# Two-layer transformer trunk with mixed attention and product-key expert layers

A Trainium2 kernel in raw Bass, and a series of changes to it. Each change is traced through the code, then its result is given.

The kernel is written for separate engine queues, and every cross-engine order comes from semaphores. Sync streams weight chunks into the slots of `raw`, ACT rounds each into `w_hi`, DVE puts the remainder in `w_lo`, and PE multiplies both against the turned activations in `h_hi` and `h_lo`, or in the "v" segment against the gated values in `g_hi` and `g_lo`. `hi_done`, `lo_done`, `chunk_used` and `pair_out` carry each chunk and each PSUM pair round this pipeline. Each of the two layers runs an input projection, attention units, an output projection added to `xs`, and an expert stage that selects with top-16 lists and one-hot matmuls. Many scratch buffers are views of the single buffer `act`, reused from phase to phase.

## The inputs

The reference program's inputs, by name, type and shape:

~~~text
x: float32 [1, 256, 1024]
norm_mix: float32 [2, 1024]
norm_ffn: float32 [2, 1024]
norm_final: float32 [1024]
ab_w_in: float32 [1, 1024, 3080]
ab_f_bias: float32 [1, 8]
ab_lambda: float32 [1, 4, 64]
ab_subln: float32 [1, 128]
ab_w_out: float32 [1, 1024, 1024]
c_w_in: float32 [1, 1024, 1536]
c_sinks: float32 [1, 16]
c_w_out: float32 [1, 1024, 1024]
peer_w_q: float32 [2, 1024, 2048]
peer_sub_keys: float32 [2, 8, 2, 128, 128]
peer_u: float32 [2, 16384, 1024]
peer_v: float32 [2, 16384, 1024]
~~~

## The kernel

This version passes the check below. Parts that the changes do not touch are left out, as marked.

~~~python
from contextlib import ExitStack
import concourse.bass as bass
import numpy as np
from concourse import mybir
F32 = mybir.dt.float32
F32R = mybir.dt.float32r
BF16 = mybir.dt.bfloat16
U32 = mybir.dt.uint32
ALU = mybir.AluOpType
ACT = mybir.ActivationFunctionType
AX_X = mybir.AxisListType.X
P = 128
D = 1024
C = D // P
T = 256
TT = T // P
DEPTH = 2
CHUNK = 64
HD = 64
ROT = HD // 4
THETA = 500000.0
EPS = 1e-6
FOX_HEADS = 8
DIFF_HEADS = 4
LAM_INIT = 0.2
SWA_HEADS = 16
PEER_HEADS = 8
HC = 2 * PEER_HEADS
KEYS = 128
TOPK = 16
NEG = -1e30
REPLACED = -3e38
AB_BLOCKS, C_BLOCKS, OUT_BLOCKS, PQ_BLOCKS = 24, 12, 8, HC
SEGMENTS = [("in", AB_BLOCKS), ("out", OUT_BLOCKS), ("pq", PQ_BLOCKS), ("u", KEYS), ("v", KEYS)]
START = {}
# ... lines 36 to 40 left out
CHUNKS = _at
RAW = 4
AHEAD = 2
HALF = KEYS // 2
TOK = 4
TURNS = HALF // RAW
CF = {}
# ... lines 48 to 52 left out
CF_COLS = _at
CB = {}
# ... lines 55 to 58 left out
CB_COLS = _at
def float_constants():
    c = np.zeros((P, CF_COLS), np.float32)
    c[:, CF["ident"]] = np.eye(P)
    c[:, CF["iota"]] = np.arange(P)
    inv = (1.0 / (np.float32(THETA) ** (np.arange(0, ROT, 2, dtype=np.float32) / np.float32(ROT)))).astype(np.float32)
    angle = (np.arange(T, dtype=np.float32)[:, None] * inv[None, :]).astype(np.float32)
    for name, f in (("cos", np.cos), ("sin", np.sin)):
        c[:, CF[name]] = f(angle).astype(np.float32).reshape(TT, P, ROT // 2).transpose(1, 0, 2).reshape(P, -1)
    c[0:8, CF["mv_scale"]] = -8.0
    c[32:40, CF["mv_add"]] = 1.0
    for h in range(FOX_HEADS):
        c[h, CF["st_add"].start + h] = 1.0
        c[32 + h, CF["st_scale"].start + h] = 8.0
    return c
def mask_constants():
    c = np.zeros((P, CB_COLS), np.float32)
    q, k = np.arange(P)[:, None], np.arange(T)[None, :]
    c[:, CB["ident"]] = np.eye(P)
    c[:, CB["fox0"]] = np.where(k[:, :P] <= q, 0, NEG)
    c[:, CB["fox1"]] = np.where(k <= q + P, 0, NEG)
    c[:, CB["chunk0"]] = np.where(k[:, :P] // CHUNK <= q // CHUNK, 0, NEG)
    c[:, CB["chunk1"]] = np.where(k // CHUNK <= (q + P) // CHUNK, 0, NEG)
    away = (q + P) // CHUNK - k // CHUNK
    c[:, CB["swa1"]] = np.where((away >= 0) & (away <= 1), 0, NEG)
    return c
def attention_units(l):
    if l == 0:
        out = [("fox", 0, range(4)), ("fox", 0, range(4, 8))]
        out += [("fox", 1, range(h, h + 2)) for h in range(0, 8, 2)]
        out += [("diff", 0, range(h, h + 2)) for h in (0, 2)]
        out += [("diff", 1, range(h, h + 1)) for h in range(DIFF_HEADS)]
        return out
    out = [("swa", 0, range(h, h + 4)) for h in range(0, SWA_HEADS, 4)]
    return out + [("swa", 1, range(h, h + 2)) for h in range(0, SWA_HEADS, 2)]
UNITS = [attention_units(0), attention_units(1)]
def trunk(nc, x, gains, gain_final, consts, masks, w_ab, w_f, f_bias, lam_vecs, subln, w_ab_out, w_c, sinks,
          w_c_out, w_pq, keys_t, u_t, v_e, out):
    with ExitStack() as ctx:
        def sb(name, shape, dt=F32):
            return ctx.enter_context(nc.sbuf_tensor(name, shape, dt))
        def psum(name, shape, dt=F32):
            return ctx.enter_context(nc.psum_tensor(name, shape, dt))
        def sem(name):
            return ctx.enter_context(nc.semaphore(name))
# ... lines 104 to 115 left out
        cf = sb("cf", [P, CF_COLS])
        cb = sb("cb", [P, CB_COLS], BF16)
        gain = sb("gain", [P, 2 * DEPTH, C])
        sink = sb("sink", [P, SWA_HEADS])
# ... lines 120 to 131 left out
        def scratch(at, *shape, dt=F32):
            size = int(np.prod(shape))
            v = act[:, at:at + size]
            if dt != F32:
                v = v.bitcast(dt)
            names = "abcd"[:len(shape)]
            if len(shape) > 1:
                v = v.rearrange(f"p ({' '.join(names)}) -> p {' '.join(names)}",
                                **{n: s for n, s in zip(names[1:], shape[1:])})
            return v
# ... lines 142 to 154 left out
        fa = scratch(14848, T)
        fe = scratch(15104, T)
        fl = scratch(15360, T)
        wf_s = scratch(8192 - D, C, P)
        station_f = scratch(4096, FOX_HEADS, T)
        vd_n = scratch(6144, TT, 512)
        H2 = HALF * T
        k_pad = scratch(H2, 2, 8, T)
        v_n = scratch(H2 + 4096, TT, 512)
        qk_n = scratch(H2 + 5120, TT, 20 * HD)
        q_t = scratch(H2 + 7680, 8, T)
        fox_q = scratch(H2 + 9728, 4, T)
        ex = scratch(H2 + 10752, 2, 512)
        pr = scratch(H2 + 11776, 2, 256)
        p_t = scratch(H2 + 12288, 2, 512)
        rope_c = scratch(H2 + 13312, 20, 2, ROT // 2)
        rope_s = scratch(H2 + 13632, 20, 2, ROT // 2)
        dsq = scratch(H2 + 13952, TT, DIFF_HEADS, P)
        sc = scratch(H2, TT, HC, KEYS)
        sc2 = scratch(H2 + 4096, 2, KEYS)
        cand = scratch(H2 + 4352, 2, TOPK, TOPK)
        cand2 = scratch(H2 + 4864, 2, TOPK * TOPK)
        sv = scratch(H2 + 5376, TT, HC, TOPK)
        si = scratch(H2 + 5888, TT, HC, TOPK, dt=U32)
        sif = scratch(H2 + 6400, TT, HC, TOPK)
        tv = scratch(H2 + 6912, TT, P)
        tp = scratch(H2 + 7168, TT, P, dt=U32)
        ab_u = scratch(H2 + 7424, 2, TT * P, dt=U32)
        ab_f = scratch(H2 + 7936, 2, TT, P)
        tsum = scratch(H2 + 8448, TT * PEER_HEADS)
        pk = scratch(H2 + 8512, 3, TT, P)
        eq = scratch(H2 + 9280, P, TOPK)
        ps_a = psum("ps_a", [P, 2, 512])
        ps_o = psum("ps_o", [P, 4, 512])
        ps_s = psum("ps_s", [P, 2, 512])
        ident = cf[:, CF["ident"]]
        iota = cf[:, CF["iota"]]
        ident_b = cb[:, CB["ident"]]
        raw_full = [sem(f"raw_full{s}") for s in range(RAW)]
        hi_done = sem("hi_done")
        lo_done = sem("lo_done")
        chunk_used = sem("chunk_used")
        pair_out = sem("pair_out")
        loads = sem("loads")
        keys_in = sem("keys_in")
        late_in = sem("late_in")
        zeroed = sem("zeroed")
        x_in = sem("x_in")
        x_new = sem("x_new")
        sq_done = sem("sq_done")
        ms_ready = sem("ms_ready")
        root_done = sem("root_done")
        y_ready = sem("y_ready")
        turned = sem("turned")
        hf_ready = sem("hf_ready")
        h_hi_done = sem("h_hi_done")
        h_ready = sem("h_ready")
        f_done = sem("f_done")
        f_abs = sem("f_abs")
        f_exp = sem("f_exp")
        f_ln = sem("f_ln")
        f_ready = sem("f_ready")
        lam_ready = sem("lam_ready")
        lam_exp = sem("lam_exp")
# ... lines 219 to 245 left out
        N_LOADS = 6
        norm_of = {("in", l): 2 * l for l in range(DEPTH)} | {("pq", l): 2 * l + 1 for l in range(DEPTH)}
        turn_of = {(s, l): 3 * l + k for l in range(DEPTH) for k, s in enumerate(("in", "out", "pq"))}
        def pair_index(l, seg, k=0):
            return (START[seg, l] - l * KEYS + k) // 2
        def ps_block(k):
            return ps_a[:, k % 4 // 2, (k % 2) * T:(k % 2 + 1) * T]
        block = ctx.enter_context(nc.Block())
        @block.sync
        def _(sp):
            for tt in range(TT):
                sp.dma_start(xs[:, tt, :], x[tt * P:(tt + 1) * P, :]).then_inc(x_in, 16)
            def load(n, src):
                if not isinstance(n, int) or n >= RAW:
                    sp.wait_ge(lo_done, n - RAW + 1)
                sp.dma_start(raw[:, slot, :], src).then_inc(raw_full[slot], 16)
            for l in range(DEPTH):
                for seg, w in (("in", w_c if l else w_ab), ("out", w_c_out if l else w_ab_out), ("pq", w_pq[l])):
                    for k in range(w.shape[0]):
                        slot = k % RAW
                        load(START[seg, l] + k, w[k])
                for seg, w in (("u", u_t[l]), ("v", v_e[l])):
                    with sp.Fori(0, KEYS // RAW) as turn:
                        for slot in range(RAW):
                            load(turn * RAW + START[seg, l] + slot, w[bass.ds(turn * RAW + slot, 1)].rearrange("a p n -> (a p) n"))
            for tt in range(TT):
                sp.wait_ge(y_out, tt + 1)
                sp.dma_start(out[tt * P:(tt + 1) * P, :], y[:, tt, :]).then_inc(stored, 16)
            sp.wait_ge(stored, 16 * TT)
        @block.gpsimd
        def _(pool):
            pool.memset(wf_s, 0.0).then_inc(zeroed, 1)
            pool.memset(bias_f[:], 0.0).then_inc(zeroed, 1)
            pool.memset(ones, 1.0).then_inc(zeroed, 1)
            pool.dma_start(cf[:], consts).then_inc(loads, 16)
            pool.dma_start(cb[:], masks).then_inc(loads, 16)
            pool.dma_start(gain[:], gains).then_inc(loads, 16)
            pool.dma_start(sink[:], sinks.partition_broadcast(P)).then_inc(loads, 16)
            pool.dma_start(lam_s, lam_vecs.partition_broadcast(P)).then_inc(loads, 16)
            pool.dma_start(sub_g, subln.partition_broadcast(P)).then_inc(loads, 16)
            pool.dma_start(keys, keys_t[0]).then_inc(keys_in, 16)
            pool.memset(k_pad, 0.0).then_inc(zeroed, 1)
            pool.wait_ge(zeroed, 4)
            for r in (0, 32):
                pool.dma_start(wf_s[:, :, r:r + FOX_HEADS], w_f).then_inc(late_in, 16)
                pool.dma_start(bias_f[r:r + FOX_HEADS, :], f_bias).then_inc(late_in, 16)
            pool.memset(newton[:], 0.0).then_inc(hots_used, 2)
            pool.memset(root[:], 0.0).then_inc(gated, 2)
            pool.wait_ge(x_new, 8)
            pool.dma_start(keys, keys_t[1]).then_inc(keys_in, 16)
            pool.memset(k_pad, 0.0).then_inc(zeroed, 1)
            pool.wait_ge(x_new, 16)
            pool.dma_start(g_fin, gain_final.partition_broadcast(P)).then_inc(late_in, 16)
        @block.scalar
        def _(sc_e):
            steps = [0]
            def link(ins):
                steps[0] += 1
                ins.then_inc(act_step, 1)
                sc_e.wait_ge(act_step, steps[0])
            def split_hi(n, slot, waits_used=True):
                if isinstance(n, int):
                    if n >= CHUNKS:
                        return
                    sc_e.wait_ge(raw_full[slot % RAW], 16 * (n // RAW + 1))
                if waits_used:
                    sc_e.wait_ge(chunk_used, n - AHEAD + 1)
                sc_e.activation(w_hi[:, slot % AHEAD, :], raw[:, slot % RAW, :], ACT.Copy).then_inc(hi_done, 1)
            def norm_squares(k):
                if k:
                    sc_e.wait_ge(x_new, 4 * k)
                else:
                    sc_e.wait_ge(x_in, 16 * TT)
                for tt in range(TT):
                    sc_e.activation(y[:, tt, :], xs[:, tt, :], ACT.Square, accum_out=rstd[:, tt:tt + 1]).then_inc(sq_done, 1)
                sc_e.wait_ge(ms_ready, MS_VALUE[k])
                sc_e.activation(root[:, 0:TT], ms[:, 0:TT], ACT.Sqrt).then_inc(root_done, 1)
            MS_VALUE = [1, 3, 4, 5, 6]
            def operand_hi(s):
                for half in range(2):
                    sc_e.wait_ge(hf_ready, 4 * s + 2 * half + 2)
                    c = slice(4 * half, 4 * half + 4)
                    sc_e.activation(h_hi[:, c, :], hf[:, c, :], ACT.Copy).then_inc(h_hi_done, 1)
            def turned_out(l, count):
                for b in range(count):
                    sc_e.wait_ge(qk_turned, 4 * l + b + 1)
                    two = ps_o[:, b % 4, :].rearrange("p (b t) -> p b t", b=2)
                    if b < count - (1 if l else 2):
                        sc_e.activation(q_t[:, 2 * b:2 * b + 2, :], two, ACT.Copy).then_inc(qk_ready, 1)
                    else:
                        keys_out(0 if l else 2 * b, two).then_inc(qk_ready, 1)
            def keys_out(at, two):
                sc_e.activation(k_pad[0:HD, 0, at:at + 2, :], two[0:HD], ACT.Copy)
                return sc_e.activation(k_pad[HD:P, 1, at:at + 2, :], two[HD:P], ACT.Copy)
            def pair(b):
                return ps_a[:, b % 2, :]
            def attention(l):
                base = len(UNITS[0]) * l
                for k, (kind, tile, heads) in enumerate(UNITS[l]):
                    u = base + k
                    maps = 4 if tile == 0 else 2
                    nk = 512 // maps
                    sc_e.wait_ge(max_done, u + 1)
                    if u >= 2:
                        sc_e.wait_ge(p_turned, u - 1)
                    if kind == "swa":
                        sc_e.activation(sink_e[:, u % 4, 0:maps], sink_e[:, u % 4, 0:maps], ACT.Exp).then_inc(exp_done, 1)
                    for m in range(maps):
                        ins = sc_e.activation(ex[:, u % 2, m * nk:(m + 1) * nk], ps_o[:, u % 2, m * nk:(m + 1) * nk],
                                              ACT.Exp, bias=neg_max[:, u % 2, m:m + 1], scale=HD ** -0.5,
                                              accum_out=den[:, u % 4, m:m + 1])
                    ins.then_inc(exp_done, 1)
            for n in range(AHEAD):
                split_hi(n, n, waits_used=False)
            for l in range(DEPTH):
                norm_squares(norm_of["in", l])
                operand_hi(turn_of["in", l])
                if l == 0:
# ... lines 364 to 368 left out
                    sc_e.activation(lsum[:], lsum[:], ACT.Exp).then_inc(lam_exp, 1)
                sc_e.wait_ge(zeroed, 4 + l)
                blocks = C_BLOCKS if l else AB_BLOCKS
                for k in range(blocks):
                    n = START["in", l] + k
                    split_hi(n + AHEAD, k + AHEAD)
                    if k % 2:
                        sc_e.wait_ge(chunk_used, n + 1)
                        b = k // 2
                        two = pair(pair_index(l, "in", k - 1))
                        rows = two.rearrange("p (b t c) -> p t b c", b=2, t=TT)
                        if l == 0:
                            lanes = [(fox_q, None)] * 4 + [(v_n, 4)] * 2 + [(qk_n, 6)] * 4 + [(vd_n, 10)] * 2
                        else:
                            lanes = [(qk_n, 0)] * 5 + [(v_n, 5)]
                        to, first = lanes[b]
                        if first is None and b < 2:
                            sc_e.activation(to[:, 2 * b:2 * b + 2, :], two.rearrange("p (b t) -> p b t", b=2), ACT.Copy)\
                                .then_inc(pair_out, 1)
                        elif first is None:
                            keys_out(2 * b - 4, two.rearrange("p (b t) -> p b t", b=2)).then_inc(pair_out, 1)
                        else:
                            dst = to[:, :, (b - first) * T:(b - first + 1) * T].rearrange("p t (b c) -> p t b c", b=2)
                            sc_e.activation(dst, rows, ACT.Copy).then_inc(pair_out, 1)
                turned_out(l, 5 if l else 4)
                attention(l)
# ... lines 395 to 398 left out
                for k in range(OUT_BLOCKS):
                    split_hi(START["out", l] + k + AHEAD, k + AHEAD)
                norm_squares(norm_of["pq", l])
                operand_hi(turn_of["pq", l])
                for k in range(PQ_BLOCKS):
                    n = START["pq", l] + k
                    split_hi(n + AHEAD, k + AHEAD)
                    if k % 2:
                        sc_e.wait_ge(chunk_used, n + 1)
                        sc_e.activation(pq_t[:, k - 1:k + 1, :],
                                        pair(pair_index(l, "pq", k - 1)).rearrange("p (b t) -> p b t", b=2), ACT.Copy)\
                            .then_inc(pair_out, 1)
                for b in range(2 * 4):
                    sc_e.wait_ge(scores_done, 8 * l + b + 1)
                    sc_e.activation(sc[:, b // 4, 4 * (b % 4):4 * (b % 4) + 4, :],
                                    ps_o[:, b % 4, :].rearrange("p (k e) -> p k e", k=4), ACT.Copy).then_inc(scores_out, 1)
                def u_chunks(turn, i0):
                    for s in range(RAW):
# ... lines 417 to 421 left out
                        if s % 2:
                            at = turn * (RAW * T) + (i0 + s - 1) * T
                            sc_e.activation(act[:, bass.ds(at, 2 * T)], ps_a[:, s // 2, :], ACT.Gelu_apprx_tanh)\
                                .then_inc(pair_out, 1)
                with sc_e.Fori(0, TURNS - 2) as turn:
                    u_chunks(turn, 0)
# ... lines 428 to 433 left out
                def g_rounded(i, slot):
                    sc_e.activation(g_hi[:, slot, :], act[:, bass.ds(i * T, T)], ACT.Copy).then_inc(g_hi_done, 1)
# ... lines 436 to 457 left out
        def _(dve):
            steps = [0]
            def link(ins):
                steps[0] += 1
                ins.then_inc(dve_step, 1)
                dve.wait_ge(dve_step, steps[0])
            def rest_lo(n, slot):
                if isinstance(n, int) and n >= CHUNKS:
                    return
                dve.wait_ge(hi_done, n + 1)
                dve.tensor_tensor(w_lo[:, slot % AHEAD, :], raw[:, slot % RAW, :], w_hi[:, slot % AHEAD, :].bitcast(F32),
                                  ALU.subtract).then_inc(lo_done, 1)
            def inverse_root(n, count):
                dve.wait_ge(root_done, n)
                r, m, t = rstd[:, 0:count], ms[:, 0:count], newton[:, 0:count]
                link(dve.reciprocal(r, root[:, 0:count]))
                link(dve.tensor_tensor(t, r, r, ALU.mult))
                link(dve.tensor_tensor(t, t, m, ALU.mult))
                link(dve.tensor_scalar(t, t, -0.5, 1.5, ALU.mult, ALU.add))
                link(dve.tensor_tensor(r, r, t, ALU.mult))
            def norm_rows(k, n):
                dve.wait_ge(sq_done, TT * (k + 1))
                dve.tensor_scalar(ms[:, 0:TT], rstd[:, 0:TT], 1.0 / D, EPS, ALU.mult, ALU.add).then_inc(ms_ready, 1)
                inverse_root(n, TT)
            def operand(s, g=None):
# ... lines 483 to 496 left out
            def norm(k, n, s):
                norm_rows(k, n)
                for tt in range(TT):
                    dve.tensor_scalar(y[:, tt, :], xs[:, tt, :], rstd[:, tt:tt + 1], None, ALU.mult).then_inc(y_ready, 1)
                operand(s, gain[:, k, :])
            def fox_gates():
# ... lines 503 to 513 left out
                dve.tensor_tensor(station_f, station_f, cf[:, CF["st_add"]].unsqueeze(2).to_broadcast(shape),
                                  ALU.add).then_inc(f_ready, 1)
            def lambda_row():
                dve.tensor_tensor(lam_p[:, 0, :], lam_s[:, 0, :], lam_s[:, 1, :], ALU.mult)
                link(dve.tensor_tensor(lam_p[:, 1, :], lam_s[:, 2, :], lam_s[:, 3, :], ALU.mult))
                dve.tensor_reduce(lsum[:], lam_p, AX_X, ALU.add).then_inc(lam_ready, 1)
                dve.wait_ge(lam_exp, 1)
                dve.memset(lamc[:, 0:1], 1.0)
                link(dve.tensor_tensor(lamc[:, 1:2], lsum[:, 1:2], lsum[:, 0:1], ALU.subtract))
                link(dve.tensor_scalar(lamc[:, 1:2], lamc[:, 1:2], -LAM_INIT, None, ALU.add))
            def rope(heads):
                for tt in range(TT):
                    both = qk_n[:, tt, 0:heads * HD].rearrange("p (h e) -> p h e", e=HD)[:, :, 0:ROT]
                    both = both.rearrange("p h (a r) -> p h a r", a=2)
                    shape = [P, heads, 2, ROT // 2]
                    for table, to in (("cos", rope_c), ("sin", rope_s)):
                        t = cf[:, CF[table]].rearrange("p (t r) -> p t r", t=TT)[:, tt, :]
                        ins = dve.tensor_tensor(to[:, 0:heads], both, t.unsqueeze(1).unsqueeze(1).to_broadcast(shape), ALU.mult)
                    link(ins)
                    dve.tensor_tensor(both[:, :, 0, :], rope_c[:, 0:heads, 0, :], rope_s[:, 0:heads, 1, :], ALU.subtract)
                    link(dve.tensor_tensor(both[:, :, 1, :], rope_c[:, 0:heads, 1, :], rope_s[:, 0:heads, 0, :], ALU.add))
                dve.sem_inc(roped, 1)
            def attention(l):
                base = len(UNITS[0]) * l
                units = UNITS[l]
                def exps(u):
                    return u + 1 if l == 0 else base + 2 * (u - base + 1)
                def maxima(k):
# ... lines 542 to 547 left out
                    if kind == "swa":
                        h = slice(heads[0], heads[0] + maps)
                        link(ins)
                        link(dve.tensor_tensor(m, m, neg_sink[:, h], ALU.min))
                        ins = dve.tensor_tensor(sink_e[:, u % 4, 0:maps], sink[:, h], m, ALU.add)
                    ins.then_inc(max_done, 1)
                def inverses(k):
# ... lines 555 to 558 left out
                    if kind == "swa":
                        link(dve.tensor_tensor(d, d, sink_e[:, u % 4, 0:maps], ALU.add))
                    link(dve.reciprocal(r, d))
                    if kind == "diff":
# ... lines 563 to 570 left out
                        dve.tensor_tensor(pr[:, u % 2, :].rearrange("p (h k) -> p h k", h=n), e[:, :, 0], e[:, :, 1],
                                          ALU.add).then_inc(probs_ready, 1)
                def p_t_out(k):
                    kind, tile, heads = units[k]
                    u = base + k
                    w = 256 if kind == "diff" else 512
                    dve.wait_ge(p_turned, u + 1)
                    if u >= 2:
                        dve.wait_ge(pv_done, u - 1)
                    dve.tensor_copy(p_t[:, u % 2, 0:w], ps_o[:, 2 + u % 2, 0:w]).then_inc(p_t_ready, 1)
# ... lines 581 to 600 left out
            def diff_norm():
                dve.wait_ge(pv_out, len(UNITS[0]))
                o = mix[:, :, 512:1024].rearrange("p t (h e) -> p t h e", h=DIFF_HEADS)
                link(dve.tensor_tensor(dsq, o, o, ALU.mult))
                link(dve.tensor_reduce(ms[:].rearrange("p (t h) -> p t h", t=TT), dsq, AX_X, ALU.add))
                dve.tensor_scalar(ms[:], ms[:], 1.0 / P, EPS, ALU.mult, ALU.add).then_inc(ms_ready, 1)
                link(dve.tensor_scalar(sub_g, sub_g, 1.0 - LAM_INIT, None, ALU.mult))
                inverse_root(2, 8)
# ... lines 609 to 612 left out
            def top16(values, indices, src, spare):
                link(dve.max(values[:, 0:8], src))
                dve.max_index(indices[:, 0:8], values[:, 0:8], src)
                link(dve.match_replace(spare, values[:, 0:8], src, REPLACED))
                link(dve.max(values[:, 8:16], spare))
                link(dve.max_index(indices[:, 8:16], values[:, 8:16], spare))
            def select(l, i):
# ... lines 620 to 625 left out
                elif i < lists + finals:
                    tt, h = divmod(i - lists, PEER_HEADS)
                    shape = [P, TOPK, TOPK]
                    link(dve.tensor_tensor(cand[:, i % 2], sv[:, tt, 2 * h, :].unsqueeze(2).to_broadcast(shape),
                                           sv[:, tt, 2 * h + 1, :].unsqueeze(1).to_broadcast(shape), ALU.add))
                    top16(tv[:, tt, h * TOPK:(h + 1) * TOPK], tp[:, tt, h * TOPK:(h + 1) * TOPK],
                          cand[:, i % 2].rearrange("p a b -> p (a b)"), cand2[:, i % 2, :])
# ... lines 633 to 641 left out
                elif i < lists + finals + 13:
# ... lines 643 to 651 left out
                    else:
                        link(dve.tensor_reduce(pk[:, side, tt, :], eq, AX_X, ALU.add))
                elif i == lists + finals + 13:
                    dve.wait_ge(top_exp, l + 1)
                    w = pk[:, 2].rearrange("p t (h k) -> p (t h) k", k=TOPK)
                    link(dve.tensor_reduce(tsum, w, AX_X, ALU.add))
                    link(dve.reciprocal(tsum, tsum))
                    dve.tensor_tensor(w, w, tsum.unsqueeze(2).to_broadcast([P, finals, TOPK]), ALU.mult).then_inc(picks_ready, 1)
            def one_hots(half, group, static):
                for k in range(TOK):
                    s = static * TOK + k
                    t = group * TOK + k
                    dve.tensor_scalar(hot_j[:, s, :], iota, picks[:, 1, bass.ds(t, 1)], None, ALU.is_equal)
                    ins = dve.tensor_scalar(hot_i[:, s, :], iota[:, half * HALF:(half + 1) * HALF],
                                            picks[:, 0, bass.ds(t, 1)], picks[:, 2, bass.ds(t, 1)], ALU.is_equal, ALU.mult)
                ins.then_inc(hots_ready, 1)
            def gate(half, bank, static):
                a = act[:, half * HALF * T:(half + 1) * HALF * T].rearrange("p (i t) -> p i t", t=T)[:, :, bass.ds(bank * 8, 8)]
                dve.tensor_tensor(a, a, ps_s[:, static, :].rearrange("p (t i) -> p i t", i=HALF), ALU.mult).then_inc(gated, 1)
            def scatter_turn(l, half, turn, n0, with_g, last):
                g0 = (2 * l + half) * HALF
                for s in range(RAW):
                    rest_lo(turn * RAW + n0 + s + AHEAD, s + AHEAD)
                    if with_g and not (last and s + AHEAD >= RAW):
                        g_rest(l, turn * RAW + s + AHEAD, s % AHEAD)
                    if not (last and s == RAW - 1):
                        dve.wait_ge(hots_used, turn * RAW + g0 + s + 2)
                        one_hots(half, turn * RAW + s + 1, (s + 1) % 2)
                    if s % 2:
                        dve.wait_ge(hots_used, turn * RAW + g0 + s + 3)
                        gate(half, turn * 2 + s // 2, s // 2 % 2)
            def g_rest(l, i, slot):
                dve.wait_ge(g_hi_done, i + KEYS * l + 1)
                dve.tensor_tensor(g_lo[:, slot, :], act[:, bass.ds(i * T, T)], g_hi[:, slot, :].bitcast(F32), ALU.subtract)\
                    .then_inc(g_lo_done, 1)
            dve.wait_ge(loads, 16 * N_LOADS)
            dve.wait_ge(x_in, 16 * TT)
            dve.wait_ge(zeroed, 3)
            dve.wait_ge(hots_used, 2)
            dve.wait_ge(gated, 2)
            for n in range(AHEAD):
                rest_lo(n, n)
            roots = [0]
            def next_root():
                roots[0] += 1
                return roots[0]
            for l in range(DEPTH):
                norm(2 * l, next_root(), turn_of["in", l])
                if l == 0:
                    fox_gates()
                    lambda_row()
                    next_root()
                for k in range(C_BLOCKS if l else AB_BLOCKS):
                    rest_lo(START["in", l] + k + AHEAD, k + AHEAD)
                dve.wait_ge(pair_out, pair_index(l, "in") + (10 if l == 0 else 5))
                rope(20 if l else 16)
                if l == 1:
                    link(dve.tensor_scalar(neg_sink[:], sink[:], -1.0, None, ALU.mult))
                attention(l)
                if l == 0:
                    diff_norm()
                dve.wait_ge(pv_out, len(UNITS[0]) * (l + 1))
                dve.sem_inc(y_ready, TT)
                operand(turn_of["out", l])
                for k in range(OUT_BLOCKS):
                    n = START["out", l] + k
                    rest_lo(n + AHEAD, k + AHEAD)
                    if k % 2:
                        dve.wait_ge(chunk_used, n + 1)
                        to = xs[:, :, (k - 1) * P:(k + 1) * P].rearrange("p t (b c) -> p t b c", b=2)
                        two = ps_a[:, pair_index(l, "out", k - 1) % 2, :].rearrange("p (b t c) -> p t b c", b=2, t=TT)
                        dve.tensor_tensor(to, to, two, ALU.add).then_inc(pair_out, 1)
                dve.wait_ge(pair_out, pair_index(l, "pq"))
                dve.sem_inc(x_new, 4)
                norm(2 * l + 1, next_root(), turn_of["pq", l])
                for k in range(PQ_BLOCKS):
                    rest_lo(START["pq", l] + k + AHEAD, k + AHEAD)
                for i in range(HALF):
                    select(l, i)
                    rest_lo(START["u", l] + i + AHEAD, i + AHEAD)
                dve.wait_ge(picks_turned, l + 1)
                dve.tensor_copy(picks[:, 0:2, :], ps_s[:, 0, :].rearrange("p (s t) -> p s t", s=2))
                dve.tensor_copy(picks[:, 2, :], ps_s[:, 1, 0:T]).then_inc(picks_out, 1)
                dve.wait_ge(picks_out, l + 1)
                for half in range(2):
                    n0 = START["u", l] + HALF if half == 0 else START["v", l]
                    dve.wait_ge(hots_used, (2 * l + half) * HALF + 1)
                    one_hots(half, 0, 0)
                    if half == 1:
                        for s in range(AHEAD):
                            g_rest(l, s, s)
                    with dve.Fori(0, TURNS - 1) as turn:
# ... lines 744 to 757 left out
                for b in range(4):
                    to = xs[:, b // 2, (b % 2) * 512:(b % 2 + 1) * 512]
                    dve.tensor_tensor(to, to, ps_o[:, b, :], ALU.add).then_inc(x_new, 1)
                dve.wait_ge(x_new, 8 * l + 8)
            norm_rows(4, next_root())
            dve.wait_ge(late_in, 80)
# ... lines 764 to 767 left out
        def _(pe):
            def transposed_block(n, k):
                o = ps_block(k)
                for c in range(C):
                    cols = slice(c * P, (c + 1) * P)
                    hi, lo = w_hi[:, k % AHEAD, cols], w_lo[:, k % AHEAD, cols]
                    pe.matmul(o, hi, h_hi[:, c, :], start=(c == 0), stop=False)
                    pe.matmul(o, hi, h_lo[:, c, :], start=False, stop=False)
                    ins = pe.matmul(o, lo, h_hi[:, c, :], start=False, stop=(c == C - 1))
                ins.then_inc(chunk_used, 1)
# ... lines 778 to 788 left out
            def turn_rows(s, src, count):
                pe.wait_ge(y_ready, count)
                for c in range(C):
                    for tt in range(TT):
                        ins = pe.transpose(ps_o[:, c // 2, (c % 2) * T + tt * P:(c % 2) * T + (tt + 1) * P],
                                           src[:, tt, c * P:(c + 1) * P], ident)
                    if c % 2:
                        ins.then_inc(turned, 1)
            def segment(l, seg, count, kinds):
                for k in range(count):
                    n = START[seg, l] + k
                    pe.wait_ge(lo_done, n + 1)
                    p = pair_index(l, seg, k)
                    if k % 2 == 0 and p >= 2:
                        pe.wait_ge(pair_out, p - 1)
                    (transposed_block if kinds[k] == "T" else row_block)(n, k)
            def turn_queries(l):
                pe.wait_ge(roped, l + 1)
                for b in range(10 if l else 8):
                    if b == 8:
                        pe.wait_ge(qk_ready, 4 * l + 1)
                    for tt in range(TT):
                        src = qk_n[:, tt, b * P:(b + 1) * P]
                        at = (b % 2) * T + tt * P
                        ins = pe.transpose(ps_o[:, b // 2 % 4, at:at + P], src, ident)
                    if b % 2:
                        ins.then_inc(qk_turned, 1)
            def attention(l):
                base = len(UNITS[0]) * l
                units = UNITS[l]
                def operands(kind, h, j):
                    if kind == "fox":
                        return fox_q[:, h // 2, :], k_pad[:, h % 2, h // 2, :]
                    if kind == "diff":
                        return q_t[:, h, :], k_pad[:, j, DIFF_HEADS + h, :]
                    g = h // 4
                    return q_t[:, h % 4 + 4 * (g // 2), :], k_pad[:, g % 2, g // 2, :]
                def logits(k):
# ... lines 827 to 829 left out
                    if u >= 2:
                        pe.wait_ge(exp_done, u - 1 if u - 2 < base or l == 0 else base + 2 * (u - 1 - base))
                    mask = cb[:, CB[{"fox": "fox", "diff": "chunk", "swa": "chunk" if tile == 0 else "swa"}[kind] + str(tile)]]
                    o = ps_o[:, u % 2, :].rearrange("p (m k) -> p m k", m=maps)
                    pe.matmul(o, ident_b, mask.unsqueeze(1).to_broadcast([P, maps, nk]), start=True, stop=False,
# ... lines 835 to 880 left out
            def scores(l):
                pe.wait_ge(keys_in, 16 * (l + 1))
                for tt in range(TT):
                    for k in range(HC):
# ... lines 885 to 887 left out
                        if tt == 0 and k % 2 == 0:
                            pe.wait_ge(pair_out, pair_index(l, "pq", k) + 1)
                        ins = pe.matmul(ps_o[:, b, (k % 4) * KEYS:(k % 4 + 1) * KEYS], pq_t[:, k, tt * P:(tt + 1) * P],
                                        keys[:, k, :], start=True, stop=True)
                        if k % 4 == 3:
                            ins.then_inc(scores_done, 1)
            def u_chunk(l, turn, i0, s):
                pe.wait_ge(lo_done, turn * RAW + START["u", l] + i0 + s + 1)
                if s % 2 == 0:
                    pe.wait_ge(pair_out, turn * 2 + (pair_index(l, "u", i0 + s) - 1))
                transposed_block(None, s)
            def scatter(l, half, turn, s):
                g0 = (2 * l + half) * HALF
                pe.wait_ge(hots_ready, turn * RAW + g0 + s + 1)
                if s % 2 == 0:
                    pe.wait_ge(gated, turn * 2 + g0 // 2 + s // 2 + 1)
                for k in range(TOK):
                    slot = s % 2 * TOK + k
                    ins = pe.matmul(ps_s[:, s // 2 % 2, slot * HALF:(slot + 1) * HALF], hot_j[:, slot, :],
                                    hot_i[:, slot, :], start=True, stop=True)
                ins.then_inc(hots_used, 1)
            def v_chunk(l, turn, i0, s):
# ... lines 910 to 915 left out
                        for b in range(2):
                            ins = pe.matmul(ps_o[:, 2 * tt + b, :], g[:, a, t], w[:, a, b * 512:(b + 1) * 512],
                                            start=False, stop=False, skip_group_check=True)
                ins.then_inc(chunk_used, 1)
            pe.wait_ge(loads, 16 * N_LOADS)
            for l in range(DEPTH):
                turn_rows(turn_of["in", l], y, TT * turn_of["in", l] + TT)
                pe.wait_ge(h_ready, 2 * turn_of["in", l] + 2)
                if l == 0:
                    pe.wait_ge(late_in, 64)
                    for c in range(C):
                        ins = pe.matmul(ps_s[:, 0, 0:T], wf_s[:, c, :], hf[:, c, :], start=(c == 0), stop=(c == C - 1))
                    ins.then_inc(f_done, 1)
                    segment(l, "in", AB_BLOCKS, "T" * 8 + "R" * 16)
                else:
                    segment(l, "in", C_BLOCKS, "R" * 12)
                turn_queries(l)
                if l == 0:
                    pe.wait_ge(f_ready, 1)
                pe.wait_ge(qk_ready, 9 if l else 4)
                pe.wait_ge(pair_out, pair_index(l, "out"))
                attention(l)
                turn_rows(turn_of["out", l], mix, TT * turn_of["out", l] + TT)
                pe.wait_ge(h_ready, 2 * turn_of["out", l] + 2)
                segment(l, "out", OUT_BLOCKS, "R" * 8)
                turn_rows(turn_of["pq", l], y, TT * turn_of["pq", l] + TT)
                pe.wait_ge(h_ready, 2 * turn_of["pq", l] + 2)
                segment(l, "pq", PQ_BLOCKS, "T" * 16)
                scores(l)
                with pe.Fori(0, TURNS) as turn:
                    for s in range(RAW):
                        u_chunk(l, turn, 0, s)
                pe.wait_ge(picks_ready, l + 1)
                for q in range(3):
                    for tt in range(TT):
                        ins = pe.transpose(ps_s[:, q // 2, (q % 2) * T + tt * P:(q % 2) * T + (tt + 1) * P], pk[:, q, tt, :], ident)
                ins.then_inc(picks_turned, 1)
                with pe.Fori(0, TURNS) as turn:
                    for s in range(RAW):
                        u_chunk(l, turn, HALF, s)
                        scatter(l, 0, turn, s)
                for b in range(4):
                    pe.matmul(ps_o[:, b, 0:P], ident_b, cb[:, CB["fox1"]][:, 0:P], start=True, stop=False,
                              skip_group_check=True)
                with pe.Fori(0, TURNS) as turn:
                    for s in range(RAW):
                        v_chunk(l, turn, 0, s)
                        scatter(l, 1, turn, s)
                with pe.Fori(0, TURNS) as turn:
                    for s in range(RAW):
                        v_chunk(l, turn, HALF, s)
SWA_ORDER = [4 * (2 * (s // 8) + s % 2) + s % 8 // 2 for s in range(SWA_HEADS)]
def by_blocks(w):
    k, n = w.shape
    return np.ascontiguousarray(w.reshape(k // P, P, n // P, P).transpose(2, 1, 0, 3)).reshape(n // P, P, k)
def laid_out(x, norm_mix, norm_ffn, norm_final, ab_w_in, ab_f_bias, ab_lambda, ab_subln, ab_w_out, c_w_in, c_sinks,
             c_w_out, peer_w_q, peer_sub_keys, peer_u, peer_v):
    import ml_dtypes
    a = {k: np.asarray(v) for k, v in locals().items() if k != "ml_dtypes"}
    fox = FOX_HEADS * HD
    w = a["ab_w_in"][0]
    cut = 3 * fox + FOX_HEADS
    w_c = a["c_w_in"][0]
    w_c_q = w_c[:, :SWA_HEADS * HD].reshape(D, SWA_HEADS, HD)[:, SWA_ORDER].reshape(D, SWA_HEADS * HD)
    gains = np.stack([a["norm_mix"][0], a["norm_ffn"][0], a["norm_mix"][1], a["norm_ffn"][1]])
    return [
        ("x", a["x"].reshape(T, D)),
        ("gains", gains.reshape(2 * DEPTH, C, P).transpose(2, 0, 1)),
        ("gain_final", a["norm_final"]),
        ("consts", float_constants()),
        ("masks", mask_constants().astype(ml_dtypes.bfloat16)),
        ("w_ab", by_blocks(np.concatenate([w[:, :3 * fox], w[:, cut:]], axis=1))),
        ("w_f", w[:, 3 * fox:cut].reshape(C, P, FOX_HEADS).transpose(1, 0, 2)),
        ("f_bias", a["ab_f_bias"].reshape(FOX_HEADS, 1)),
        ("lam_vecs", a["ab_lambda"][0]),
        ("subln", a["ab_subln"][0]),
        ("w_ab_out", by_blocks(a["ab_w_out"][0])),
        ("w_c", by_blocks(np.concatenate([w_c_q, w_c[:, SWA_HEADS * HD:]], axis=1))),
        ("sinks", a["c_sinks"][0]),
        ("w_c_out", by_blocks(a["c_w_out"][0])),
        ("w_pq", np.stack([by_blocks(a["peer_w_q"][l]) for l in range(DEPTH)])),
        ("keys_t", a["peer_sub_keys"].reshape(DEPTH, HC, KEYS, P).transpose(0, 3, 1, 2)),
        ("u_t", a["peer_u"].reshape(DEPTH, KEYS, KEYS, C, P).transpose(0, 1, 4, 3, 2).reshape(DEPTH, KEYS, P, D)),
        ("v_e", a["peer_v"].reshape(DEPTH, KEYS, P, D)),
    ]
def kernel(**inputs):
    import concourse.bacc as bacc
    from concourse.bass_utils import run_bass_kernel_spmd
    nc = bacc.Bacc("TRN2", target_bir_lowering=False, num_devices=1)
    arrays, args = {}, []
    for name, a in laid_out(**inputs):
        a = np.ascontiguousarray(a)
        arrays[f"in_{name}"] = a
        args.append(nc.dram_tensor(f"in_{name}", a.shape, mybir.dt.from_np(a.dtype), kind="ExternalInput").ap())
    args.append(nc.dram_tensor("out_trunk", (T, D), F32, kind="ExternalOutput").ap())
# ... lines 1011 to 1014 left out
~~~

## The check

Each version is built for the chip and then run in the instruction-level simulator with its race detector on. The run must end, and the outputs must be finite and agree with the reference within bounds. A version can fail by a data race (a PSUM bank conflict among them), a semaphore race, a deadlock, NaN or inf, wrong values, a read of memory that it has not written, or a refusal by the build. The simulator fills memory that was never written with NaN and refuses most reads of bytes that still belong to an earlier tile.

## Change 1, to the kernel above

~~~diff
--- before.py
+++ after.py
@@ -933,6 +933,7 @@
                 if l == 0:
                     pe.wait_ge(f_ready, 1)
                 pe.wait_ge(qk_ready, 9 if l else 4)
+                pe.wait_ge(zeroed, 7 if l else 5)
                 pe.wait_ge(pair_out, pair_index(l, "out"))
                 attention(l)
                 turn_rows(turn_of["out", l], mix, TT * turn_of["out", l] + TT)
~~~

The change adds a PE wait on `zeroed` ahead of each layer's `attention`, for 5 in the first layer and 7 in the second. Two things are to be checked: whether `zeroed` can reach 5 without depending on work that PE does after this wait, and whether the increments of `zeroed` in the whole kernel add up to the 7 awaited in the second layer.

Pool raises `zeroed` four times near its start, with the memsets of `wf_s`, `bias_f[:]`, `ones` and `k_pad`. Its fifth increment is on the second `pool.memset(k_pad, 0.0).then_inc(zeroed, 1)`, which stands behind `pool.wait_ge(x_new, 8)`. In layer 0, DVE raises `x_new` by 4 with `dve.sem_inc(x_new, 4)` and by 1 in each of the four closing adds. All of these come after `dve.wait_ge(chunk_used, n + 1)` for the "out" chunks, which PE handles in `segment(l, "out", OUT_BLOCKS, "R" * 8)`. PE issues that segment after `attention(l)`.

The circle closes in layer 0. PE waits for `zeroed` at 5 with the count at 4. Pool's fifth increment waits for `x_new` at 8, DVE cannot raise `x_new` until "out" chunks are used, and PE cannot reach them.

Pool's block is printed whole and its increments add up to 4 + 1 = 5, against the 7 awaited in layer 1. That is a second fault, but layer 0 stops PE first. The kernel deadlocks.

Verdict: it deadlocks.

Result: the version deadlocked.

~~~text
DeadlockException: Deadlock detected!
simulate(): machine quiescent with 23 timeline(s) still parked — deadlock:
  core 0 I-111: parked on SemWait { wait: SyncWait { sync_type: semaphore, id: 105, ant_name: Some("lo_done"), wait_mode: sem_ge_imm, wait_value: Some(27), wait_reg: None }, receive_overhead_ns: 0 }
  core 0 I-1803: parked on SemWait { wait: SyncWait { sync_type: semaphore, id: 132, ant_name: Some("logits_done"), wait_mode: sem_ge_imm, wait_value: Some(1), wait_reg: None }, receive_overhead_ns: 7 }
  core 0 I-1805: parked on DeviceAcquire { device: Engine { engine: DVE, component: WAIT_STAGE }, role: OTHER, parts: DeviceParts { mask: 65535, mode: 0 } }
  core 0 I-1807: parked on DeviceAcquire { device: Engine { engine: DVE, component: WAIT_STAGE }, role: OTHER, parts: DeviceParts { mask: 65535, mode: 0 } }
[cut]
~~~

## Change 2, to the kernel above

~~~diff
--- before.py
+++ after.py
@@ -170,6 +170,7 @@
         rope_c = scratch(H2 + 13312, 20, 2, ROT // 2)
         rope_s = scratch(H2 + 13632, 20, 2, ROT // 2)
         dsq = scratch(H2 + 13952, TT, DIFF_HEADS, P)
+        cb_in = scratch(H2 + 14976, CB_COLS)
         sc = scratch(H2, TT, HC, KEYS)
         sc2 = scratch(H2 + 4096, 2, KEYS)
         cand = scratch(H2 + 4352, 2, TOPK, TOPK)
@@ -197,6 +198,7 @@
         pair_out = sem("pair_out")
         loads = sem("loads")
         keys_in = sem("keys_in")
+        masks_ready = sem("masks_ready")
         late_in = sem("late_in")
         zeroed = sem("zeroed")
         x_in = sem("x_in")
@@ -278,7 +280,7 @@
             pool.memset(bias_f[:], 0.0).then_inc(zeroed, 1)
             pool.memset(ones, 1.0).then_inc(zeroed, 1)
             pool.dma_start(cf[:], consts).then_inc(loads, 16)
-            pool.dma_start(cb[:], masks).then_inc(loads, 16)
+            pool.dma_start(cb_in, masks).then_inc(loads, 16)
             pool.dma_start(gain[:], gains).then_inc(loads, 16)
             pool.dma_start(sink[:], sinks.partition_broadcast(P)).then_inc(loads, 16)
             pool.dma_start(lam_s, lam_vecs.partition_broadcast(P)).then_inc(loads, 16)
@@ -685,6 +687,7 @@
                 dve.tensor_tensor(g_lo[:, slot, :], act[:, bass.ds(i * T, T)], g_hi[:, slot, :].bitcast(F32), ALU.subtract)\
                     .then_inc(g_lo_done, 1)
             dve.wait_ge(loads, 16 * N_LOADS)
+            dve.tensor_copy(cb[:], cb_in).then_inc(masks_ready, 1)
             dve.wait_ge(x_in, 16 * TT)
             dve.wait_ge(zeroed, 3)
             dve.wait_ge(hots_used, 2)
@@ -970,8 +973,7 @@
     return np.ascontiguousarray(w.reshape(k // P, P, n // P, P).transpose(2, 1, 0, 3)).reshape(n // P, P, k)
 def laid_out(x, norm_mix, norm_ffn, norm_final, ab_w_in, ab_f_bias, ab_lambda, ab_subln, ab_w_out, c_w_in, c_sinks,
              c_w_out, peer_w_q, peer_sub_keys, peer_u, peer_v):
-    import ml_dtypes
-    a = {k: np.asarray(v) for k, v in locals().items() if k != "ml_dtypes"}
+    a = {k: np.asarray(v) for k, v in locals().items()}
     fox = FOX_HEADS * HD
     w = a["ab_w_in"][0]
     cut = 3 * fox + FOX_HEADS
@@ -983,7 +985,7 @@
         ("gains", gains.reshape(2 * DEPTH, C, P).transpose(2, 0, 1)),
         ("gain_final", a["norm_final"]),
         ("consts", float_constants()),
-        ("masks", mask_constants().astype(ml_dtypes.bfloat16)),
+        ("masks", mask_constants()),
         ("w_ab", by_blocks(np.concatenate([w[:, :3 * fox], w[:, cut:]], axis=1))),
         ("w_f", w[:, 3 * fox:cut].reshape(C, P, FOX_HEADS).transpose(1, 0, 2)),
         ("f_bias", a["ab_f_bias"].reshape(FOX_HEADS, 1)),
~~~

The change sends the masks as float32, loads them into a new scratch view `cb_in`, and has DVE copy them into `cb`, incrementing `masks_ready`. Two things are to be checked: whether the DVE write of `cb` is ordered before every PE read of it, and whether the columns of `cb_in` lie inside `act` and stay untouched by other writers until the copy has read them.

DVE issues the copy right after `dve.wait_ge(loads, 16 * N_LOADS)`. Six DMAs of 16 make 96, so `cb_in` has landed. PE reads `cb` in `attention(0)`, after `turn_rows` has waited for `y_ready` at 2. DVE raises `y_ready` in `norm`, behind the five linked operations of `inverse_root`. The Trainium skill, page "VectorE: DVE Perf Modes", says that one intervening DVE operation already removes a stale read after a write on DVE itself, and its page "PSUM — Partial Sum Buffer" says that VectorE's queue is strict FIFO. Five operations, each awaited to its completion, stand between the copy and `y_ready`, so the copy is done before PE reads, although PE never awaits `masks_ready`.

The six entries of `mask_constants` take 128 + 128 + 256 + 128 + 256 + 256 = 1152 columns. `dsq` ends at `H2 + 14976`, where `cb_in` begins, and `cb_in` ends at `H2 + 16128`. `H2` is 16384, and `gate` slices `act` up to column 32768, so the view fits. No other `scratch` view printed reaches past `H2 + 14976`, and Pool's memset of `k_pad` stops at `H2 + 4096`. ACT's Gelu writes sweep these columns only after its wait on `ms_ready`, which DVE raises behind the copy. Both places hold.

Verdict: it passes the check.

Result: the version passed the check.

## Change 3, to the kernel above

~~~diff
--- before.py
+++ after.py
@@ -720,9 +720,10 @@
                         dve.wait_ge(chunk_used, n + 1)
                         to = xs[:, :, (k - 1) * P:(k + 1) * P].rearrange("p t (b c) -> p t b c", b=2)
                         two = ps_a[:, pair_index(l, "out", k - 1) % 2, :].rearrange("p (b t c) -> p t b c", b=2, t=TT)
-                        dve.tensor_tensor(to, to, two, ALU.add).then_inc(pair_out, 1)
-                dve.wait_ge(pair_out, pair_index(l, "pq"))
-                dve.sem_inc(x_new, 4)
+                        ins = dve.tensor_tensor(to, to, two, ALU.add)
+                        ins.then_inc(x_new, 1)
+                dve.wait_ge(x_new, 8 * l + 4)
+                dve.sem_inc(pair_out, 4)
                 norm(2 * l + 1, next_root(), turn_of["pq", l])
                 for k in range(PQ_BLOCKS):
                     rest_lo(START["pq", l] + k + AHEAD, k + AHEAD)
~~~

The change makes each residual add of the "out" segment increment `x_new` instead of `pair_out`, then raises `pair_out` by 4 once all four adds are done. Two things are to be checked: whether each wait on `x_new` is still met only after the adds it guards, and whether `pair_out` reaches the values PE awaits in `segment` before the last "out" pairs.

In layer 0 the four odd `k` of the "out" loop add 4 to `x_new`. `norm_squares` for "pq" waits for `4 * k` with `k` = 1, so it passes only after the fourth add. The closing adds bring 8, which Pool and the next norm await, and layer 1 repeats this from 8 to 12 and 16. The waits on `x_new` keep their meaning.

For `pair_out`, ACT raises it 12 times in the "in" segment, once per pair of 24 blocks. "out" starts at chunk 24, so its pairs are 12 to 15. In `segment`, PE waits for `p - 1`: 11 at `k` = 0, 12 at `k` = 2 and 13 at `k` = 4. The count is still 12, because the adds now raise `x_new`.

PE stops before chunk 28, so `chunk_used` stays at 28. ACT's `split_hi` for chunk 30 needs 29, and DVE's `rest_lo` for it needs `hi_done` at 31. `dve.sem_inc(pair_out, 4)` stands behind all four adds, and only two can run. The circle is closed and the kernel deadlocks.

Verdict: it deadlocks.

Result: the version deadlocked.

~~~text
DeadlockException: Deadlock detected!
simulate(): machine quiescent with 47 timeline(s) still parked — deadlock:
  core 0 I-119: parked on SemWait { wait: SyncWait { sync_type: semaphore, id: 105, ant_name: Some("lo_done"), wait_mode: sem_ge_imm, wait_value: Some(31), wait_reg: None }, receive_overhead_ns: 0 }
  core 0 I-2030: parked on SemWait { wait: SyncWait { sync_type: semaphore, id: 104, ant_name: Some("hi_done"), wait_mode: sem_ge_imm, wait_value: Some(31), wait_reg: None }, receive_overhead_ns: 7 }
  core 0 I-2032: parked on DeviceAcquire { device: Engine { engine: DVE, component: WAIT_STAGE }, role: OTHER, parts: DeviceParts { mask: 65535, mode: 0 } }
  core 0 I-2034: parked on DeviceAcquire { device: Engine { engine: DVE, component: WAIT_STAGE }, role: OTHER, parts: DeviceParts { mask: 65535, mode: 0 } }
[cut]
~~~

## Change 4, on top of change 2

~~~diff
--- before.py
+++ after.py
@@ -934,6 +934,7 @@
                     segment(l, "in", C_BLOCKS, "R" * 12)
                 turn_queries(l)
                 if l == 0:
+                    pe.wait_ge(masks_ready, 1)
                     pe.wait_ge(f_ready, 1)
                 pe.wait_ge(qk_ready, 9 if l else 4)
                 pe.wait_ge(pair_out, pair_index(l, "out"))
@@ -973,7 +974,8 @@
     return np.ascontiguousarray(w.reshape(k // P, P, n // P, P).transpose(2, 1, 0, 3)).reshape(n // P, P, k)
 def laid_out(x, norm_mix, norm_ffn, norm_final, ab_w_in, ab_f_bias, ab_lambda, ab_subln, ab_w_out, c_w_in, c_sinks,
              c_w_out, peer_w_q, peer_sub_keys, peer_u, peer_v):
-    a = {k: np.asarray(v) for k, v in locals().items()}
+    import ml_dtypes
+    a = {k: np.asarray(v) for k, v in locals().items() if k != "ml_dtypes"}
     fox = FOX_HEADS * HD
     w = a["ab_w_in"][0]
     cut = 3 * fox + FOX_HEADS
~~~

The change adds a first-layer PE wait for `masks_ready` to reach 1 and restores the `ml_dtypes` import and its filter in `laid_out`. Two things are to be checked: whether the DVE copy that increments `masks_ready` depends on nothing PE does after that wait, and whether `laid_out` still yields only the input arrays in `a` and masks in the dtype of `cb_in`.

The copy stands on DVE directly behind `dve.wait_ge(loads, 16 * N_LOADS)`, a wait for 96. Pool issues the six DMAs that raise `loads`, 16 each, after three memsets and before its first wait, `pool.wait_ge(zeroed, 4)`. None of these lines waits for PE. The copy thus runs and brings `masks_ready` to 1 whatever PE does, and the new wait for 1 is met by one increment. It also sits ahead of `attention(0)`, so PE's reads of `ident_b` and the masks follow the completed write of `cb`.

In `laid_out`, `locals()` after the import holds the 16 parameters and `ml_dtypes`. The filter `if k != "ml_dtypes"` drops the module, leaving 16 arrays in `a`, the same keys as without the import. The masks entry remains `mask_constants()`, built with `np.float32`. `kernel` declares its tensor with `mybir.dt.from_np(a.dtype)`, so it is float32, and `cb_in` comes from `scratch` with the default `F32`. The DMA moves equal dtypes, and DVE rounds to BF16. Both places hold.

Verdict: it passes the check.

Result: the version passed the check.

## Change 5, to the kernel above

~~~diff
--- before.py
+++ after.py
@@ -983,7 +983,7 @@
         ("gains", gains.reshape(2 * DEPTH, C, P).transpose(2, 0, 1)),
         ("gain_final", a["norm_final"]),
         ("consts", float_constants()),
-        ("masks", mask_constants().astype(ml_dtypes.bfloat16)),
+        ("masks", mask_constants()),
         ("w_ab", by_blocks(np.concatenate([w[:, :3 * fox], w[:, cut:]], axis=1))),
         ("w_f", w[:, 3 * fox:cut].reshape(C, P, FOX_HEADS).transpose(1, 0, 2)),
         ("f_bias", a["ab_f_bias"].reshape(FOX_HEADS, 1)),
~~~

The change passes the masks to the kernel as float32 instead of bfloat16, while `cb` stays a BF16 buffer filled by the same `pool.dma_start`. Two things are to be checked: whether a DMA issued from the gpsimd queue may convert float32 `masks` to BF16 `cb`, and whether the values landing in `cb`, `NEG` included, serve PE as the host-rounded ones did.

`kernel` declares each input with `mybir.dt.from_np(a.dtype)`, so `masks` is now a float32 tensor, while `cb` is `sb("cb", [P, CB_COLS], BF16)`. The transfer is `pool.dma_start(cb[:], masks)`, issued from the Pool queue. The Trainium skill, page "DMA: Bandwidth & Descriptors", allows a cast during a DMA only on the software path, which is the path that GpSimd issues. The conversion is therefore legal on this queue. The element counts of the two sides stay equal, and the DMA still adds 16 to `loads`, so `pe.wait_ge(loads, 16 * N_LOADS)` still covers it.

`mask_constants` holds only 0, 1 and `NEG`. Zero and one are exact in BF16, so `ident_b` and the zeros taken from `CB["fox1"]` by the four matmuls before the "v" chunks are unchanged. `NEG` is -1e30, inside BF16's range, and rounding moves it by less than one percent. ACT scales logits by `HD ** -0.5`, 0.125, before `ACT.Exp`, so a masked entry near -1.25e29 gives 0. The masks serve PE as before.

Verdict: it passes the check.

Result: the version passed the check.
